# A change to a kernel

A Trainium2 kernel in raw Bass. Each change is traced through the code before it is run; then its result is given, and at the end why.

## The inputs

From the reference program:

~~~python
D_MODEL = 1024
BATCH = 1
SEQ = 1024
DEPTH = 2
DEC_BATCH = 8
DEC_SEQ = 4
PAST_LEN = 256
PAGE_SIZE = 128
N_A_LAYERS = DEPTH // 2
N_B_LAYERS = DEPTH - N_A_LAYERS
D_RNN = D_MODEL
N_RG_BLOCKS = 8
RG_BLOCK = D_RNN // N_RG_BLOCKS
RG_CONV_W = 4
RG_C = 8.0
HEAD_DIM = 64
N_HEADS = D_MODEL // (2 * HEAD_DIM)
D_K = N_HEADS * 2 * HEAD_DIM
D_V = N_HEADS * 2 * HEAD_DIM
ATTN_SCALE = HEAD_DIM ** -0.5
D_FF = 3 * D_MODEL
FFN_CONV_W = 3
N_BUCKETS = 32
MAX_DISTANCE = 128
Q_BLOCK = 128
EPS = 1e-6
NEG_INF = -1e30
kernel_name = 'yoco_rglru_diffattn_step'
~~~

The reference program's inputs, by name, type and shape:

~~~text
x_prompt: float32 [1, 1024, 1024]
x_sample: float32 [8, 4, 1024]
state_rglru_h: float32 [1, 8, 1024]
state_rglru_conv: float32 [1, 8, 3, 1024]
state_ffn_conv: float32 [2, 8, 2, 6144]
cache_k: float32 [20, 128, 8, 2, 64]
cache_v: float32 [20, 128, 8, 128]
page_table: int32 [8, 2]
rel_bias: float32 [32, 8]
norm_mix: float32 [2, 1024]
norm_ffn: float32 [2, 1024]
final_norm: float32 [1024]
rg_w_in: float32 [1, 1024, 2048]
rg_conv_w: float32 [1, 4, 1024]
rg_conv_b: float32 [1, 1024]
rg_w_a: float32 [1, 8, 128, 128]
rg_b_a: float32 [1, 1024]
rg_w_x: float32 [1, 8, 128, 128]
rg_b_x: float32 [1, 1024]
rg_lambda: float32 [1, 1024]
rg_w_out: float32 [1, 1024, 1024]
kv_norm: float32 [1024]
w_kv: float32 [1024, 2048]
attn_w_q: float32 [1, 1024, 1024]
lam_q1: float32 [1, 64]
lam_k1: float32 [1, 64]
lam_q2: float32 [1, 64]
lam_k2: float32 [1, 64]
attn_subln: float32 [1, 128]
attn_w_o: float32 [1, 1024, 1024]
ffn_w_up: float32 [2, 1024, 6144]
ffn_conv_w: float32 [2, 3, 6144]
ffn_conv_b: float32 [2, 6144]
ffn_w_down: float32 [2, 3072, 1024]
~~~

## The kernel

This version passes the check below. Parts that the changes do not touch are left out, as marked.

~~~python
from contextlib import ExitStack
import numpy as np
import concourse.bass as bass
from concourse import mybir
P = 128
D = 1024
KT = D // P
SEQ = 1024
NB, NS = 8, 4
TS = NB * NS
T = SEQ + TS
NCH = 3
# ... lines 13 to 18 left out
HD = 64
# ... lines 20 to 31 left out
F_UNITS = 6 * GROUPS
U_A = U_F0 + F_UNITS
U_O = U_A + 3 * NH
# ... lines 35 to 39 left out
F_ACCS = 12 * GROUPS
A_A = A_F0 + F_ACCS
A_O = A_A + 2
# ... lines 43 to 57 left out
def accs_after():
# ... lines 59 to 71 left out
    out += [A_A + 1, A_A + 2] + [None] * (3 * NH - 2)
# ... lines 73 to 84 left out
NFC = (FW + 1) * 2 * FT
NCOL = C_FW + 2 * NFC
REL0 = SEQ - 1
LINE = SEQ + P
SG = 4
SBB = NB // SG
NKEY = PAST + NS
# ... lines 92 to 98 stand in the diff
    return TILES[g % 8]
# ... lines 100 to 108 stand in the diff
        h, t = divmod(g, 8)
        if 2 <= g < STEPS + 2:
            order += [("w", g - 2, b) for b in range(halves(g - 2))]
        if g < STEPS and t == 2:
            order += [("v", h, 0), ("v", h, 1), ("v", h, 2)]
        if g < STEPS and t in (0, 2, 4):
            order.append((("scores", "weights", "output")[t // 2], h))
# ... lines 116 to 125 left out
def program(nc, I, O, S):
    F32, F32R, I32 = mybir.dt.float32, mybir.dt.float32r, mybir.dt.int32
    ALU, ACT = mybir.AluOpType, mybir.ActivationFunctionType
    X_AXIS = mybir.AxisListType.X
    with ExitStack() as ctx:
# ... lines 131 to 139 left out
        X = sb("x", [P, KT, T])
# ... lines 141 to 170 left out
        RINV = sb("inverse_rms", [P, T])
# ... lines 172 to 184 left out
        LAMV = at("lam_vectors", [P, 4, HD], F32, a0)
        LAMP = at("lam_products", [P, 2, HD], F32, a0 + 1024)
# ... lines 187 to 191 left out
        def region(lo, hi):
            o = [lo]
            def place(name, shape, dt=F32):
                t = at(name, shape, dt, o[0])
                o[0] += (4 * int(np.prod(shape[1:])) + 31) // 32 * 32
                assert o[0] <= hi, name
# ... lines 198 to 201 left out
        QHI, QLO, KHI, KLO = ([] for _ in range(4))
        for p, place in enumerate((xr, yr)):
            for name, hi, lo in (("q", QHI, QLO), ("k", KHI, KLO)):
                hi.append(place(f"{name}_high{p}", [P, SEQ], F32R))
                lo.append(place(f"{name}_low{p}", [P, SEQ], F32R))
        KC = xr("k_pages", [P, NB * NPG, PAGE])
        VC = xr("v_pages", [P, NB * NPG, P])
        RAW = [yr(f"raw{p}", [P, T]) for p in range(2)]
# ... lines 210 to 237 left out
        PS = ctx.enter_context(nc.psum_tensor("psum", [P, 8, 512], F32))
        def sem(name):
            return ctx.enter_context(nc.semaphore(name))
        w_in = [sem("w_in0"), sem("w_in1")]
        w_hi, w_lo = sem("w_hi"), sem("w_lo")
        g_in = [sem("g_in0"), sem("g_in1")]
        g_hi, g_lo = sem("g_hi"), sem("g_lo")
        acc_done = sem("acc_done")
        acc_free = [sem("acc_free0"), sem("acc_free1")]
        sq_done, sum_done, sum_mm, root_done = (
            sem(n) for n in ("sq_done", "sum_done", "sum_mm", "root_done"))
        nhi_done, nlo_done, xn_free, yt_done = (
            sem(n) for n in ("nhi_done", "nlo_done", "xn_free", "yt_done"))
        x_in = [sem(f"x_in{k}") for k in range(KT)]
        c_in, lam_in, tab_in, rst_in, fst_in = (
            sem(n) for n in ("c_in", "lam_in", "tab_in", "rst_in", "fst_in"))
        pool_const, act_const, dve_const, scal_done = (
            sem(n) for n in ("pool_const", "act_const", "dve_const", "scal_done"))
        line_mm, line_read, row_out, line_out = (
            sem(n) for n in ("line_mm", "line_read", "row_out", "line_out"))
        rec_in = sem("rec_in")
        rec_state, rec_tap, rec_used, xc_ready, xch_ready, xcl_ready, gel_ready, s_ready, sqrt_ready, h_done, y_done = (
            sem(n) for n in ("rec_state", "rec_tap", "rec_used", "xc_ready", "xch_ready", "xcl_ready",
                             "gel_ready", "s_ready", "sqrt_ready", "h_done", "y_done"))
        FS = [{n: sem(f"{n}{i}") for n in ("u_state", "u_used", "tap_done", "vc_ready", "gc_ready", "gg_ready",
                                           "hf_ready", "hh_ready", "hl_ready", "tail_out")}
              for i in range(2)]
        x_out, x_back = sem("x_out"), sem("x_back")
# ... lines 266 to 271 stand in the diff
        bias_in = [sem("bias_in0"), sem("bias_in1")]
        s_done, ttr_done, e_done, wc_done = (
            sem(n) for n in ("s_done", "ttr_done", "e_done", "wc_done"))
        osq_done, var_done, std_done, on_done = (
            sem(n) for n in ("osq_done", "var_done", "std_done", "on_done"))
        o_out, o_back = sem("o_out"), [sem(f"o_back{h}") for h in range(NH - 1)]
        pages_in, kc_in, vc_in, sb_in = (sem(n) for n in ("pages_in", "kc_in", "vc_in", "sb_in"))
        mask_in, sb_ready, sexp_done, spn_done, sc1_done, sw_done = (
            sem(n) for n in ("mask_in", "sb_ready", "sexp_done", "spn_done", "sc1_done", "sw_done"))
        osm_done, sosq_done, sostd_done, son_done, osh_done, osl_done = (
            sem(n) for n in ("osm_done", "sosq_done", "sostd_done", "son_done", "osh_done", "osl_done"))
        rg_out = sem("rg_out")
        y_out = sem("y_out")
        dve_step, act_step = sem("dve_step"), sem("act_step")
# ... lines 286 to 291 left out
        def as_acc(line):
            return line.rearrange("p (c t) -> p c t", c=NCH)
        def acc(a):
            s = a % 2
            return PS[:, 3 * s:3 * s + 3, 0:CH]
# ... lines 297 to 303 left out
        def val(base, i=None, m=0):
            return base if i is None else i * m + base
        def wait_acc(eng, a, i=None, m=0):
            eng.wait_ge(acc_done, val(a + 1, i, m))
        def wait_read(eng, a, i=None, m=0):
            eng.wait_ge(acc_free[a % 2], val(a // 2 + 1, i, m // 2))
        def wait_room(eng, a, i=None, m=0):
            if a >= 2:
                wait_read(eng, a - 2, i, m)
        def bank(e):
            return 6 + EV[e] % 2
        def wait_event(eng, *e):
            eng.wait_ge(ev_done, EV[e] + 1)
        def wait_event_read(eng, *e):
            eng.wait_ge(ev_free[EV[e] % 2], EV[e] // 2 + 1)
        def wait_weights_read(eng, g):
# ... lines 320 to 327 stand in the diff
            return 16 * sum(1 for u in range(n % 2, n + 1, 2) if u % 3)
        class Steps:
            def __init__(self, eng, s):
                self.eng, self.s, self.n = eng, s, 0
            def __call__(self, ins):
                ins.then_inc(self.s, 1)
                self.n += 1
                self.eng.wait_ge(self.s, self.n)
        @block.sync
        def _(sp):
            def load_weights(s, u):
                sp.dma_start(WRAW[:, s], I["w"][bass.ds(u, 1)].rearrange("u p k f -> p (u k) f")
                             ).then_inc(w_in[s], 16)
            def pairs(lo, hi):
                for u in range(lo, hi):
                    sp.wait_ge(w_lo, u - 1)
                    load_weights(u % 2, u)
            def load_gates(n):
                if n >= 2:
                    sp.wait_ge(g_lo, n - 1)
                sp.dma_start(GRAW[:, n % 2], I["gates"][n]).then_inc(g_in[n % 2], 16)
            def load_x(k):
                sp.dma_start(X[:, k, :], I["x"][:, k, :]).then_inc(x_in[k], 16)
            load_x(0)
            sp.dma_start(COL[:, :], I["columns"]).then_inc(c_in, 16)
# ... lines 353 to 357 left out
            sp.dma_start(LAMV[:, :, :], I["lam"]).then_inc(lam_in, 16)
            sp.dma_start(TAB[0:BUCKETS, :], I["rel_bias"]).then_inc(tab_in, 16)
            sp.dma_start(HOT[:, :], I["one_hot"]).then_inc(tab_in, 16)
            load_gates(0)
            sp.dma_start(RST[:, :, :, :], I["rg_conv_state"]).then_inc(rst_in, 16)
            sp.dma_start(H0[:, :, :], I["rg_h_state"]).then_inc(rst_in, 16)
# ... lines 364 to 366 left out
            sp.dma_start(FST[:, :, :, :], I["ffn_state"][0]).then_inc(fst_in, 16)
# ... lines 368 to 372 left out
            pairs(U_OUT, U_A)
            def strip(h):
                line = S["line"][h:h + 1, P - 1:P - 1 + P * (LINE - 1)]
                sp.dma_start(BIAS[:, h % 2], line.rearrange("h (p m) -> p (h m)", m=LINE - 1)[:, 0:SEQ]
                             ).then_inc(bias_in[h % 2], 16)
            def sample_bias(h):
                for r in range(NS):
                    off = REL0 - PAST - r
                    sp.dma_start(SBI[r:P:NS, TS:SCOLS + NS],
                                 S["row"][h:h + 1, off:off + NKEY].to_broadcast([P // NS, NKEY])
                                 ).then_inc(sb_in, 16)
            def key_pages(h):
                for c in range(NB * NPG):
                    sp.dma_start(KC[:, c], I["cache_k"][bass.ds(page[c], 1), :, h:h + 1, :].rearrange(
                        "n d h s -> d (n h s)")).then_inc(kc_in, 16)
            def value_pages(h):
                for c in range(NB * NPG):
                    sp.dma_start(VC[:, c], I["cache_v"][bass.ds(page[c], 1), :, h:h + 1, :].rearrange(
                        "n s h e -> s (n h e)")).then_inc(vc_in, 16)
            pairs(U_A, U_A + 2)
            sp.wait_ge(line_out, 16)
            strip(0)
            strip(1)
            sample_bias(0)
            sp.dma_start(PT[:, :], I["page_table"]).then_inc(pages_in, 16)
            sp.dma_start(SMK[:, :], I["sample_rows"]).then_inc(mask_in, 16)
            pairs(U_A + 2, U_A + 4)
            sp.wait_ge(pages_in, 16)
# ... lines 401 to 406 stand in the diff
            for h in range(NH):
                for n in (3 * h + 5, 3 * h + 6):
                    if n < 3 * NH:
                        pairs(U_A + n, U_A + n + 1)
                if h + 1 < NH:
                    wait_event(sp, "scores", h)
                    key_pages(h + 1)
                    wait_event_read(sp, "scores", h)
                    sample_bias(h + 1)
                if 3 * h + 7 < 3 * NH:
                    pairs(U_A + 3 * h + 7, U_A + 3 * h + 8)
                if h + 1 < NH:
                    wait_event(sp, "output", h)
                    value_pages(h + 1)
                if 0 < h < NH - 1:
                    sp.wait_ge(ttr_done, 16 * h)
                    strip(h + 1)
            pairs(U_O, U_O + 2)
            sp.wait_ge(chunk_done, PRODUCTS // KT)
            for h in range(NH - 1):
                sp.wait_ge(o_out, 16 * (h + 1))
                sp.dma_start(XNL[:, h, 0:SEQ].bitcast(F32), S["o"][:, h, :]).then_inc(o_back[h], 16)
                if h == NH - 3:
                    wait_event(sp, "output", NH - 1)
                    sp.wait_ge(s_done, 16 * (NH - 1))
                    sp.wait_ge(x_out, 16)
                    sp.dma_start(X[:, :, :], S["x"]).then_inc(x_back, 16)
            pairs(U_O + 2, NU)
            for k in range(KT):
                sp.wait_ge(yt_done, k + 1)
                sp.dma_start(O["y"][:, k, :], Y[:, k, :]).then_inc(y_out, 16)
            sp.wait_ge(y_out, 16 * KT)
            sp.wait_ge(rg_out, 32)
            for s in range(2):
                sp.wait_ge(kv_out[s], outs_by(3 * NH - 2 + s))
                sp.wait_ge(FS[s]["tail_out"], 16)
        @block.gpsimd
        def _(pool):
# ... lines 445 to 448 left out
            pool.affine_select(out=IDENT[:, :], in_=IDENT[:, :], compare_op=ALU.not_equal, fill=1.0,
                               base=0, pattern=[[-1, P]], channel_multiplier=1).then_inc(pool_const, 1)
            def split(u, used, i=None, m=0, stride=0):
                s = u % 2
                if used:
                    pool.wait_ge(acc_done, val(used, i, stride))
                pool.wait_ge(w_in[s], val(16 * (u // 2 + 1), i, 8 * m))
                pool.tensor_scalar(WHI[:, s], WRAW[:, s], 1.0, 0.0, ALU.mult, ALU.add
                                   ).then_inc(w_hi, 1)
                pool.wait_ge(w_hi, val(u + 1, i, m))
                pool.tensor_tensor(WLO[:, s], WRAW[:, s], WHI[:, s].bitcast(F32), ALU.subtract
                                   ).then_inc(w_lo, 1)
            def straight(lo, hi):
                for u in range(lo, hi):
# ... lines 463 to 498 left out
            def split_scaled(n):
                u = U_A + n
                s = u % 2
                if n < 4:
                    pool.wait_ge(acc_done, AFTER[u - 2])
                else:
                    pool.wait_ge(chunk_done, 3 * (n - 3))
                pool.wait_ge(w_in[s], 16 * (u // 2 + 1))
                gain = C_GKV if n % 3 else C_GMIX1
                pool.tensor_tensor(WRAW[:, s], WRAW[:, s],
                                   COL[:, gain:gain + KT].unsqueeze(2).to_broadcast([P, KT, P]),
                                   ALU.mult).then_inc(w_gain, 1)
                pool.wait_ge(w_gain, n + 1)
                pool.tensor_scalar(WHI[:, s], WRAW[:, s], 1.0, 0.0, ALU.mult, ALU.add
                                   ).then_inc(w_hi, 1)
                pool.wait_ge(w_hi, u + 1)
                pool.tensor_tensor(WLO[:, s], WRAW[:, s], WHI[:, s].bitcast(F32), ALU.subtract
                                   ).then_inc(w_lo, 1)
            def low_qk(n):
                h, k = divmod(n, 3)
                hi, lo = ((QHI, QLO), (KHI, KLO))[k]
# ... lines 520 to 530 stand in the diff
                    low_qk(n)
            for n in (3 * NH - 2,):
                if n % 3 < 2:
                    low_qk(n)
            for j in range(2):
                pool.wait_ge(chunk_done, 3 * (3 * NH + j - 3))
                split(U_O + j, 0)
# ... lines 538 to 540 left out
        def _(pe):
            def product(s, k, a, hi, lo, start, stop, whi=WHI, wlo=WLO):
                for w, r, first, final in ((whi, hi, True, False), (wlo, hi, False, False),
                                           (whi, lo, False, True)):
# ... lines 545 to 549 left out
            def unit(u, a, i=None, m=0, stride=0, lows=None, release=False):
                pe.wait_ge(w_lo, val(u + 1, i, m))
                wait_room(pe, a, i, stride)
                for k in range(KT):
                    if lows is not None:
                        pe.wait_ge(nlo_done, lows + k + 1)
                    last = product(u % 2, k, a, XNH[:, k, :], XNL[:, k, :], k == 0, k == KT - 1)
                    if release and k < KT - 1:
                        last.then_inc(xn_free, 1)
                last.then_inc(acc_done, 1)
# ... lines 560 to 586 left out
            def first(j, ks):
                for k in ks:
                    pe.wait_ge(nlo_done, k + 1)
# ... lines 590 to 603 left out
            unit(unit_gate(0), acc_gate(0))
            diag(0)
            unit(unit_rec(2), acc_rec(2))
            diag(1)
            for n in range(3, KT):
                unit(unit_rec(n), acc_rec(n))
                unit(unit_gate(n - 2), acc_gate(n - 2))
                diag(n - 1)
            unit(unit_gate(KT - 2), acc_gate(KT - 2))
            diag(KT - 1)
            unit(unit_gate(KT - 1), acc_gate(KT - 1), release=True)
            for k in range(KT):
                pe.wait_ge(nlo_done, KT + k + 1)
# ... lines 617 to 623 left out
            for i in range(0, KT // 2 - 2):
                for s in range(2):
                    unit(U_OUT + 2 + s, A_OUT + 2 + s, i, 2, 2)
            unit(U_OUT + KT - 2, A_OUT + KT - 2)
            unit(U_OUT + KT - 1, A_OUT + KT - 1, release=True)
            def ffn(l, u0, a0, lows, norm):
                def up(u, a, i=None, lows=None):
                    for j in range(4):
                        unit(u + j, a + j, i, 12, 24, lows if j == 0 else None)
                        if lows is not None and j == 0:
                            norm_sum(norm)
                def down(u, a, g, i=None):
                    pe.wait_ge(FS[l]["hl_ready"], val(2 * g + 2, i, 4))
                    for o in range(KT):
                        s = (u + o // 4) % 2
                        if o % 4 == 0:
                            pe.wait_ge(w_lo, val(u + o // 4 + 1, i, 12))
# ... lines 641 to 648 left out
                    for g in range(2):
                        up(u0 + 4 + 6 * g, up_acc(a0, g + 1, 0), i)
                        down(u0 + 8 + 6 * g, down_acc(a0, g, 0), g, i)
                g = GROUPS - 1
                u = u0 + 4 + 6 * (g - 1)
                up(u, up_acc(a0, g, 0))
                down(u + 4, down_acc(a0, g - 1, 0), g - 1)
# ... lines 656 to 663 stand in the diff
                    q, k = divmod(j, KT)
                    m, c = divmod(q, NCH)
                    if j == 0:
                        wait_read(pe, A_A)
                    if q >= 2 and k == 0:
                        pe.wait_ge(raw_done, q - 1)
                    if c == 0 and k == 0:
                        pe.wait_ge(w_lo, U_A + 2 + m + 1)
                    s, cols = (U_A + m) % 2, slice(c * CH, (c + 1) * CH)
                    pe.matmul(PS[:, q % 2, 0:CH], WHI[:, s, k, :], XNH[:, k, cols],
                              start=(k == 0), stop=False)
                    pe.matmul(PS[:, q % 2, 0:CH], WLO[:, s, k, :], XNH[:, k, cols],
                              start=False, stop=False)
                    last = pe.matmul(PS[:, q % 2, 0:CH], WHI[:, s, k, :], XNL[:, k, cols],
                                     start=False, stop=(k == KT - 1))
                    if k == KT - 1:
                        last.then_inc(chunk_done, 1)
                pos[0] = min(pos[0] + n, PRODUCTS)
# ... lines 682 to 685 left out
            def scores(g):
# ... lines 687 to 689 left out
                if t == 0:
                    pe.wait_ge(qkl_done, 2 * h + 2)
                if g:
                    pe.wait_ge(ttr_done, 2 * g)
                for b in range(0, n, 512):
                    w = min(512, n - b)
                    for j, (q, k) in enumerate(((QHI, KHI), (QLO, KHI), (QHI, KLO))):
                        for c in range(2):
                            rows = slice(c * HD, (c + 1) * HD)
# ... lines 699 to 721 left out
            def turn_values(h):
                n = 3 * h + 2
                wait_raw(pe, n)
                for half in range(2):
                    z = open_event("v", h, half)
                    for b in range(4):
                        j = 4 * half + b
                        last = pe.transpose(PS[:, z, b * P:(b + 1) * P],
                                            RAW[n % 2][:, j * P:(j + 1) * P], IDENT[:, :])
                    last.then_inc(ev_done, 1)
                z = open_event("v", h, 2)
                pe.transpose(PS[0:TS, z, 0:P], RAW[n % 2][:, SEQ:T], IDENT[:, :]).then_inc(ev_done, 1)
# ... lines 734 to 785 left out
            def project(ks):
                for k in ks:
                    pe.wait_ge(nlo_done, 4 * KT + k + 1)
                    for j in range(2):
                        if k == 0:
                            pe.wait_ge(w_lo, U_O + j + 1)
                        last = product(j, k, A_O + j, XNH[:, k, :], XNL[:, k, :], k == 0, k == KT - 1)
                        if k == KT - 1:
                            last.then_inc(acc_done, 1)
            fill(LEAD)
# ... lines 796 to 807 stand in the diff
                    sample_weights(h)
                if t == 4:
                    sample_output(h)
                if t == 5:
# ... lines 812 to 818 stand in the diff
            values(STEPS - 3)
            pe.wait_ge(sosq_done, 1)
            z = open_event("squares")
            pe.matmul(PS[:, z, 0:NH * TS], ONES[:, :], OSQ[:, :, :].rearrange("p h t -> p (h t)"),
                      start=True, stop=True).then_inc(ev_done, 1)
            turn_weights(STEPS - 1)
            pe.wait_ge(raw_done, PRODUCTS // KT)
# ... lines 826 to 835 left out
            for s in range(2, KT):
                unit(U_O + s, A_O + s, release=(s == KT - 1))
# ... lines 838 to 843 left out
        def _(act):
            step = Steps(act, act_step)
            def square(r, k):
                if k >= 2:
                    act.wait_ge(sum_done, KT * r + k - 1)
                act.activation(Z[k % 2][:, 0:T], X[:, k, :], ACT.Square).then_inc(sq_done, 1)
            def high(gain, k):
                act.activation(XNH[:, k, :], X[:, k, :], ACT.Copy, scale=col(gain + k)
                               ).then_inc(nhi_done, 1)
            def root(r):
                act.wait_ge(sum_mm, r + 1)
                act.activation(RINV[:, 0:SEQ].rearrange("p (b t) -> p b t", b=2), PS[:, 6:8, :],
                               ACT.Sqrt, bias=EPSC[:, :], scale=1.0 / D).then_inc(root_done, 1)
                act.activation(RINV[:, SEQ:T], PS[:, 2, CH:CH + TS], ACT.Sqrt, bias=EPSC[:, :],
# ... lines 858 to 870 left out
            act.activation(CARRY[:, 10:11], EPSC[:, :], ACT.Copy)
            def raw(n):
                act.wait_ge(sum_done, KT)
                wait_acc(act, acc_rec(n))
                act.activation(as_acc((Z[1], Z[3])[n][:, 0:T]), acc(acc_rec(n)), ACT.Copy
                               ).then_inc(acc_free[acc_rec(n) % 2], 1)
            def bias_line():
                act.wait_ge(line_mm, 1)
                act.activation(BLN[:, 0:SEQ].rearrange("h (c n) -> h c n", c=2), PS[0:NH, 6:8, :],
                               ACT.Copy, scale=-1.0).then_inc(line_read, 1)
                act.wait_ge(line_read, 1)
                act.wait_ge(dve_const, 3)
                act.dma_start(S["row"], BLN[:, :]).then_inc(row_out, 16)
# ... lines 884 to 899 left out
            def tap(n):
                act.wait_ge(rec_used, n + 1)
                act.activation(samples(Z[4], RW - 1)[:, :, 0:RW - 1], RST[:, n], ACT.Copy
# ... lines 903 to 911 left out
            def xc_high(n):
# ... lines 913 to 915 left out
                act.activation(XCH[:, :], XCS[n % 2][:, 0:T], ACT.Copy).then_inc(xch_ready, 1)
# ... lines 917 to 920 left out
            def recurrence(n):
# ... lines 922 to 924 left out
                act.activation(as_acc(Z[6][:, 0:T]), acc(acc_diag(n)), ACT.Tanh, scale=0.5,
                               bias=HBA[:, n:n + 1]).then_inc(acc_free[acc_diag(n) % 2], 1)
                wait_acc(act, acc_diag(n) + 1)
                act.wait_ge(h_done, n + 1)
                act.activation(as_acc(Z[1][:, 0:T]), acc(acc_diag(n) + 1), ACT.Tanh, scale=0.5,
                               bias=HBX[:, n:n + 1]).then_inc(acc_free[(acc_diag(n) + 1) % 2], 1)
# ... lines 931 to 939 left out
            def y_high(k):
                act.wait_ge(y_done, k + 1)
                act.wait_ge(xn_free, k + 1) if k < KT - 1 else wait_acc(act, acc_gate(KT - 1))
                act.activation(XNH[:, k, :], Y[:, k, :], ACT.Copy).then_inc(nhi_done, 1)
# ... lines 944 to 962 left out
            act.dma_start(S["line"].rearrange("h (p i) -> p h i", p=P),
                          S["row"].unsqueeze(0).to_broadcast([P, NH, LINE])).then_inc(line_out, 16)
            act.dma_start(O["rg_conv"], RTAIL[:, :, :, :]).then_inc(rg_out, 16)
            act.dma_start(O["rg_h"], HTAIL[:, :, :]).then_inc(rg_out, 16)
            def ffn(l, a0):
                q = FS[l]
                TMP = (Z[6], Z[3])
                def up(g, i=None):
                    for t in range(2):
                        f = 2 * g + t
                        for v in range(2):
                            n = 2 * f + v
                            if n >= 2:
                                act.wait_ge(q["u_used"], val(n - 1, i, 8))
# ... lines 977 to 979 left out
                            act.activation(samples(Z[4 + v], FW - 1)[:, :, 0:FW - 1], src, ACT.Copy
# ... lines 981 to 983 left out
                            act.wait_ge(q["u_state"], val(n + 1, i, 8))
                            if f:
                                act.wait_ge(q["gc_ready" if v else "vc_ready"], val(f, i, 4))
# ... lines 987 to 990 left out
                            act.activation(TMP[v][:, 0:m], Z[4 + v][:, 0:m], ACT.Identity,
                                           scale=w0, bias=wb).then_inc(q["tap_done"], 1)
                        act.wait_ge(q["gc_ready"], val(f + 1, i, 4))
                        act.activation(Z[1][:, 0:T], Z[1][:, 0:T], ACT.Gelu_apprx_tanh
                                       ).then_inc(q["gg_ready"], 1)
                        act.wait_ge(q["hf_ready"], val(f + 1, i, 4))
                        if g >= 2:
                            wait_acc(act, down_acc(a0, g - 2, KT - 1), i, 24)
                        act.activation(HHI[:, f % 4, :], Z[2][:, 0:T], ACT.Copy
# ... lines 1000 to 1004 left out
                        up(g, i)
                up(GROUPS - 1)
                act.wait_ge(q["u_used"], 4 * GROUPS)
                act.dma_start(O["ffn_conv"][l], FTAIL[:, :, :, :]).then_inc(q["tail_out"], 16)
            norm_after_units(1, A_OUT, C_GFFN0, 0)
            act.wait_ge(fst_in, 16)
            ffn(0, A_F0)
# ... lines 1012 to 1021 stand in the diff
                if h >= 2:
                    act.wait_ge(s_done, 16 * (h - 1))
                elif h == 0:
                    act.wait_ge(x_out, 16)
                act.activation((QHI, KHI)[k][h % 2][:, :], RAW[n % 2][:, 0:SEQ], ACT.Copy
                               ).then_inc(qkh_done, 1)
            def sample_queries(h):
# ... lines 1029 to 1032 left out
                for c in range(2):
                    q = slice(c * HD, (c + 1) * HD)
                    for bb in range(SBB):
                        o = bb * (P + NS) + 8 * c
                        new = RAW[3 * h % 2][q, SEQ + bb * SG * NS:SEQ + (bb + 1) * SG * NS]
                        last = act.activation(
                            QP[q, o:o + P].rearrange("p (j y) -> p j y", j=SG)[:, :, 0:NS],
                            new.rearrange("p (j s) -> p j s", j=SG), ACT.Copy)
                last.then_inc(qs_done, 1)
            def keys_out(h):
                n = 3 * h + 1
                act.dma_start(O["k"][:, h, :], RAW[n % 2][:, :]).then_inc(kv_out[n % 2], 16)
                if h:
                    wait_event(act, "scores", h - 1)
                act.activation(KS[:, :], RAW[n % 2][:, SEQ:T], ACT.Copy).then_inc(ks_done, 1)
            def values_out(h):
                n = 3 * h + 2
                wait_raw(act, n)
                act.dma_start(O["v"][:, h, :], RAW[n % 2][:, :]).then_inc(kv_out[n % 2], 16)
                for half in range(2):
                    wait_event(act, "v", h, half)
                    act.activation(V[h % 2][:, 4 * half:4 * half + 4, :].rearrange("p t e -> p (t e)"),
                                   PS[:, bank(("v", h, half)), :], ACT.Copy
# ... lines 1056 to 1059 left out
                act.activation(VS[0:TS, :], PS[0:TS, bank(("v", h, 2)), 0:P], ACT.Copy
                               ).then_inc(ev_free[EV["v", h, 2] % 2], 1)
            def weights_back(g):
# ... lines 1063 to 1065 left out
                for half in range(halves(g)):
                    e = ("w", g, half)
                    wait_event(act, *e)
                    lo, hi = 512 * half, min(n, 512 * half + 512)
                    act.activation(WTS[g % 2][:, lo:hi], PS[:, bank(e), 0:hi - lo], ACT.Copy
# ... lines 1071 to 1088 left out
            def output_back(h, half):
# ... lines 1090 to 1093 left out
                act.activation(OTB[:, 512 * half:512 * (half + 1)], PS[:, bank(e), :], ACT.Copy,
                               scale=SUBG[:, :]).then_inc(ev_free[EV[e] % 2], 1)
                if half == 1:
                    wait_event_read(act, "ot", h, 0)
                    wait_event_read(act, "ot", h, 1)
                    act.dma_start(S["o"][:, h, :], OTB[:, :]).then_inc(o_out, 16)
# ... lines 1100 to 1103 left out
            def sample_second(h):
# ... lines 1105 to 1108 left out
                for g in range(NPG + 1):
                    rows = TS if g == 0 else P
                    out = SCN[:, :] if g == 0 else SC1[:, g - 1, :]
                    act.activation(out.rearrange("p (j r) -> p j r", j=SG),
                                   PS[0:rows, bank(e), g * P:(g + 1) * P].rearrange(
                                       "p (j r) -> p j r", j=SG)[:, :, 8:16], ACT.Copy
                                   ).then_inc(sc1_done, 1)
            def sample_back(h):
# ... lines 1117 to 1120 left out
                act.activation(SOUT[:, :, :].rearrange("p b e -> p (b e)"), PS[:, bank(e), 0:SBB * P],
                               ACT.Copy).then_inc(ev_free[EV[e] % 2], 1)
            def high_o(h):
                act.wait_ge(o_back[h], 16)
                act.activation(XNH[:, h, 0:SEQ], XNL[:, h, 0:SEQ].bitcast(F32), ACT.Copy
# ... lines 1126 to 1171 left out
            act.activation(XNH[:, :, SEQ:T], OSM[:, :, :], ACT.Copy, scale=SUBG[:, :]
# ... lines 1173 to 1177 left out
            for half in range(2):
                e = ("ot", NH - 1, half)
                wait_event(act, *e)
                act.activation(XNH[:, NH - 1, 512 * half:512 * (half + 1)], PS[:, bank(e), :], ACT.Copy,
# ... lines 1182 to 1191 left out
        def _(dve):
            step = Steps(dve, dve_step)
            MUL, ADD, SUB = ALU.mult, ALU.add, ALU.subtract
# ... lines 1195 to 1208 left out
            def evac_line(a, line, hist, i=None, m=0):
# ... lines 1210 to 1212 left out
                dve.tensor_tensor(line[:, hist:hist + c2].rearrange("p (c t) -> p c t", c=2),
                                  PS[:, b:b + 2, 0:CH],
                                  RINV[:, 0:c2].rearrange("p (c t) -> p c t", c=2), MUL)
                dve.tensor_tensor(line[:, hist + c2:hist + SEQ], PS[:, b + 2, 0:left],
                                  RINV[:, c2:SEQ], MUL)
                dve.tensor_tensor(samples(line, hist)[:, :, hist:hist + NS],
                                  PS[:, b + 2, left:CH].rearrange("p (b s) -> p b s", b=NB),
                                  RINV[:, SEQ:T].rearrange("p (b s) -> p b s", b=NB), MUL
                                  ).then_inc(acc_free[a % 2], 1)
            def evac(a, line, i=None, m=0):
                wait_acc(dve, a, i, m)
                dve.tensor_tensor(as_acc(line), acc(a), as_acc(RINV[:, :]), MUL
                                  ).then_inc(acc_free[a % 2], 1)
            def add_square(r, k):
                dve.wait_ge(sq_done, KT * r + k + 1)
# ... lines 1228 to 1233 left out
            def low(m, gain, k):
                dve.wait_ge(nhi_done, KT * m + k + 1)
                dve.scalar_tensor_tensor(XNL[:, k, :], X[:, k, :], col(gain + k),
                                         XNH[:, k, :].bitcast(F32), MUL, SUB).then_inc(nlo_done, 1)
            def inverse(r):
                dve.wait_ge(root_done, 2 * r + 2)
                step(dve.reciprocal(RINV[:, :], RINV[:, :]))
            def low_plain(done, k):
                dve.wait_ge(nhi_done, done + k + 1)
                dve.tensor_tensor(XNL[:, k, :], X[:, k, :], XNH[:, k, :].bitcast(F32), SUB
                                  ).then_inc(nlo_done, 1)
            def add_to_x(a, k, i=None, m=0, tm=0):
                wait_acc(dve, a, i, m)
                x = X[:, k, :] if not tm else tile(X, k, i, tm)
                dve.tensor_tensor(as_acc(x), acc(a), as_acc(x), ADD).then_inc(acc_free[a % 2], 1)
# ... lines 1249 to 1278 left out
            step(dve.tensor_tensor(NLAM[:, 2:3], NLAM[:, 1:2], NLAM[:, 0:1], SUB))
            step(dve.tensor_scalar(NLAM[:, 3:4], NLAM[:, 2:3], LAM_INIT, None, SUB))
            inverse(0)
            dve.wait_ge(rst_in, 32)
            REC, TI, SQ, A_, S_, G_ = Z[4], Z[1], Z[2], Z[3], Z[6], Z[5]
            def scaled_line(n):
                src = (TI, A_)[n]
                wait_read(dve, acc_rec(n))
                dve.tensor_tensor(REC[:, RW - 1:RW - 1 + SEQ], src[:, 0:SEQ], RINV[:, 0:SEQ], MUL)
                dve.tensor_tensor(samples(REC, RW - 1)[:, :, RW - 1:RW - 1 + NS],
                                  src[:, SEQ:T].rearrange("p (b s) -> p b s", b=NB),
                                  RINV[:, SEQ:T].rearrange("p (b s) -> p b s", b=NB), MUL
# ... lines 1291 to 1305 left out
            def xc_low(n):
                dve.wait_ge(xch_ready, n + 1)
                dve.tensor_tensor(XCL[:, :], XCS[n % 2][:, 0:T], XCH[:, :].bitcast(F32), SUB
                                  ).then_inc(xcl_ready, 1)
            def gate(n):
                if n:
                    dve.wait_ge(y_done, n)
                evac(acc_gate(n), G_[:, 0:T])
# ... lines 1314 to 1338 left out
            def y_low(k):
                dve.wait_ge(nhi_done, KT + k + 1)
                dve.tensor_tensor(XNL[:, k, :], Y[:, k, :], XNH[:, k, :].bitcast(F32), SUB
                                  ).then_inc(nlo_done, 1)
# ... lines 1343 to 1371 left out
            def norm_after_units(r, a0, m, gain):
# ... lines 1373 to 1380 left out
                inverse(r)
            norm_after_units(1, A_OUT, 2, C_GFFN0)
            def ffn(l, a0):
                q = FS[l]
                TMP = (Z[6], Z[3])
                def taps(g, t, v, i):
                    c = C_FW + l * NFC + v * FT + 2 * g + t
                    return [col(c + j * 2 * FT, None if i is None else i * 4) for j in range(FW + 1)]
                def arrived(g, t, v, i):
                    n = 2 * (2 * g + t) + v
                    if n >= 2:
# ... lines 1392 to 1398 stand in the diff
                    elif f:
                        dve.wait_ge(q["hf_ready"], val(f, i, 4))
                def tails(g, t, v, i):
                    c = v * FT + 2 * g + t
                    at_ = slice(c, c + 1) if i is None else bass.ds(i * 4 + c, 1)
                    src = Z[4 + v]
                    dve.tensor_copy(FTAIL[:, at_, 0, :].rearrange("p a s -> p (a s)"),
                                    src[:, SEQ:SEQ + FW - 1])
                    dve.tensor_copy(FTAIL[:, at_, 1:NB + 1, :].rearrange("p a b s -> p (a b) s"),
                                    samples(src, FW - 1)[:, :, NS:NS + FW - 1]
# ... lines 1409 to 1414 stand in the diff
                    tails(g, t, v, i)
                def gated(f, i):
                    dve.wait_ge(q["vc_ready"], val(f + 1, i, 4))
                    if f:
                        dve.wait_ge(q["hl_ready"], val(f, i, 4))
                    dve.wait_ge(q["gg_ready"], val(f + 1, i, 4))
                    dve.tensor_tensor(Z[2][:, 0:T], Z[0][:, 0:T], Z[1][:, 0:T], MUL
                                      ).then_inc(q["hf_ready"], 1)
                def low_h(f, i):
                    dve.wait_ge(q["hh_ready"], val(f + 1, i, 4))
                    dve.wait_ge(q["hf_ready"], val(f + 1, i, 4))
                    dve.tensor_tensor(HLO[:, f % 4, :], Z[2][:, 0:T], HHI[:, f % 4, :].bitcast(F32),
                                      SUB).then_inc(q["hl_ready"], 1)
                def group(g, i=None):
                    f = 2 * g
                    def outs(lo, hi):
                        if g:
                            for o in range(lo, hi):
                                add_to_x(down_acc(a0, g - 1, o), o, i, 24)
                    convolved(g, 0, 0, i)
                    convolved(g, 0, 1, i)
                    gated(f, i)
# ... lines 1437 to 1445 stand in the diff
                    gated(f + 1, i)
                    outs(3, 4)
                    low_h(f + 1, i)
                    outs(4, KT)
                step(dve.memset(Z[4][:, 0:FW - 1], 0.0))
                step(dve.memset(Z[5][:, 0:FW - 1], 0.0))
                group(0)
                for i in range(0, (GROUPS - 2) // 2):
                    group(1, i)
                    group(2, i)
                group(GROUPS - 1)
            ffn(0, A_F0)
            for k in range(KT):
                add_to_x(down_acc(A_F0, GROUPS - 1, k), k)
                if k:
                    low_plain(3 * KT, k - 1)
# ... lines 1462 to 1479 stand in the diff
                    dve.wait_ge(qkl_done, 2 * h + 1)
                    dve.wait_ge(qs_done, h + 1)
                elif k == 1:
                    dve.wait_ge(qkl_done, 2 * h + 2)
                    dve.wait_ge(ks_done, h + 1)
                    dve.wait_ge(kv_out[n % 2], outs_by(n - 2))
                else:
# ... lines 1487 to 1489 left out
            def evac_chunks(upto):
                for q in range(taken[0], upto):
                    m, c = divmod(q, NCH)
                    n = m + 2
                    cols = slice(c * CH, (c + 1) * CH)
                    if c == 0:
                        line_free(n)
                    dve.wait_ge(chunk_done, q + 1)
                    if n % 3 == 0:
                        dve.scalar_tensor_tensor(RAW[n % 2][:, cols], PS[:, q % 2, 0:CH], -HD ** -0.5,
                                                 RINV[:, cols], MUL, MUL).then_inc(raw_done, 1)
                    else:
# ... lines 1502 to 1507 stand in the diff
                if g >= 16 and g % 8 == 0:
                    wait_event(dve, "ot", h - 2, 1)
                e = EV["o", g]
                dve.tensor_copy(OQ[:, h % 2, i, :], PS[:, 6 + e % 2, 0:P]).then_inc(ev_free[e % 2], 1)
            def biased(g):
                h, t = divmod(g, 8)
                n = (tile_of(g) + 1) * P
# ... lines 1515 to 1602 left out
            def low_o(h):
                dve.wait_ge(nhi_done, 4 * KT + h + 1)
                dve.tensor_tensor(XNL[:, h, 0:SEQ], XNL[:, h, 0:SEQ].bitcast(F32),
                                  XNH[:, h, 0:SEQ].bitcast(F32), SUB).then_inc(nlo_done, 1)
            for g in range(STEPS):
                h, t = divmod(g, 8)
                if g >= 4:
                    output_rows(g - 4)
                if t == 1:
                    sample_biased(h)
                if t == 3:
                    sample_combined(h)
# ... lines 1615 to 1621 stand in the diff
                    sample_biases(h)
                if t == 2:
                    sample_normalized(h)
                if h and t == 4:
                    variance(h - 1)
                if h and t == 5:
                    scaled(h - 1)
# ... lines 1629 to 1635 stand in the diff
            combine(STEPS - 1)
            output_rows(STEPS - 3)
            wait_event_read(dve, "squares")
            step(dve.reciprocal(OSQ[:, :, :], OSQ[:, :, :]))
            dve.tensor_tensor(OSM[:, :, :], OSM[:, :, :], OSQ[:, :, :], MUL).then_inc(son_done, 1)
            dve.wait_ge(osh_done, 1)
            dve.scalar_tensor_tensor(XNL[:, :, SEQ:T], OSM[:, :, :], SUBG[:, :],
                                     XNH[:, :, SEQ:T].bitcast(F32), MUL, SUB).then_inc(osl_done, 1)
# ... lines 1644 to 1648 left out
            for half in range(2):
# ... lines 1650 to 1652 left out
                dve.scalar_tensor_tensor(XNL[:, NH - 1, cols], PS[:, 6 + e % 2, :], SUBG[:, :],
                                         XNH[:, NH - 1, cols].bitcast(F32), MUL, SUB
# ... lines 1655 to 1657 left out
            dve.memset(CARRY[:, 6:7], 0.0).then_inc(nlo_done, 1)
# ... lines 1659 to 1664 left out
            inverse(4)
            for k in range(KT):
                dve.scalar_tensor_tensor(Y[:, k, :], X[:, k, :], col(C_GOUT + k), RINV[:, :],
# ... lines 1668 to 1705 left out
def kernel(x_prompt, x_sample, state_rglru_h, state_rglru_conv, state_ffn_conv, cache_k, cache_v,
# ... lines 1707 to 1732 left out
    inputs = {
# ... lines 1734 to 1737 left out
        "lam": np.broadcast_to(lam, (P, 4, HD)),
# ... lines 1739 to 1751 left out
    I = {k: nc.dram_tensor(f"in_{k}", v.shape, dt.from_np(v.dtype), kind="ExternalInput").ap()
         for k, v in inputs.items()}
    O = {k: nc.dram_tensor(f"out_{k}", s, dt.float32, kind="ExternalOutput").ap()
         for k, s in _OUTPUTS.items()}
    S = {k: nc.dram_tensor(f"scratch_{k}", s, dt.float32, kind="Internal").ap()
         for k, s in {"x": (P, KT, T), "row": (NH, LINE), "line": (NH, P * LINE),
                       "o": (P, NH, SEQ)}.items()}
    program(nc, I, O, S)
# ... lines 1760 to 1768 left out
    return (c(y[:SEQ].reshape(1, SEQ, D)), c(y[SEQ:].reshape(NB, NS, D)),
            c(h[None, :1]), c(rc[None, :1]), c(fc[:, :1]),
            c(k[:SEQ].reshape(1, SEQ, NH, 2, HD)), c(v[:SEQ].reshape(1, SEQ, NH, 2 * HD)),
            c(h[None, 1:]), c(rc[None, 1:]), c(fc[:, 1:]),
            c(k[SEQ:].reshape(NB, NS, NH, 2, HD)), c(v[SEQ:].reshape(NB, NS, NH, 2 * HD)))
~~~

## The check

Each version is built for the chip and then run in the instruction-level simulator with its race detector on. The run must end, and the outputs must be finite and agree with the reference within bounds. A version can fail by a data race, a semaphore race, a deadlock, NaN or inf, wrong values, a read of memory that it has not written, or a refusal by the build. The simulator fills memory that was never written with NaN and refuses most reads of bytes that still belong to an earlier tile.

## Change 1, to the kernel above

~~~diff
--- before.py
+++ after.py
@@ -92,7 +92,8 @@
 SCOLS = TS + PAST
 TILES = (0, 7, 1, 6, 2, 5, 3, 4)
 STEPS = NH * 8
-LEAD = 16
+LEAD = 24
+FIRST = 28
 RATE = 9
 PRODUCTS = (3 * NH - 2) * NCH * KT
 def tile_of(g):
@@ -100,9 +101,11 @@
 def halves(g):
     return tile_of(g) // 4 + 1
 def filled(g):
-    return min(LEAD + RATE * (g + 1), PRODUCTS)
+    return LEAD if g < 0 else FIRST if g == 0 else min(16 + RATE * (g + 1), PRODUCTS)
+def portion(g):
+    return (filled(g) - filled(g - 1)) // 3
 def chunks_by(g, more):
-    return min(LEAD + RATE * g + more, PRODUCTS) // KT
+    return (filled(g - 1) + more) // KT
 def ring_order():
     order = []
     for g in range(STEPS + 3):
@@ -266,6 +269,7 @@
         w_gain = sem("w_gain")
         chunk_done, raw_done = sem("chunk_done"), sem("raw_done")
         qkh_done, qkl_done = sem("qkh_done"), sem("qkl_done")
+        q0_ready = sem("q0_ready")
         q_zero, qs_done, ks_done = sem("q_zero"), sem("qs_done"), sem("ks_done")
         kv_out = [sem("kv_out0"), sem("kv_out1")]
         ev_done, ev_free = sem("ev_done"), [sem("ev_free0"), sem("ev_free1")]
@@ -320,8 +324,10 @@
             for b in range(halves(g)):
                 wait_event_read(eng, "w", g, b)
         def wait_raw(eng, n):
-            if n < 2:
-                wait_read(eng, A_A + n)
+            if n == 0:
+                eng.wait_ge(q0_ready, 1)
+            elif n == 1:
+                wait_read(eng, A_A + 1)
             else:
                 eng.wait_ge(raw_done, 3 * (n - 1))
         def outs_by(n):
@@ -401,6 +407,8 @@
             page = [sp.value_load(PT[0:1, c:c + 1], min_val=0, max_val=NPOOL - 1)
                     for c in range(NB * NPG)]
             sp.wait_ge(x_out, 16)
+            sp.wait_ge(sq_done, 3 * KT)
+            sp.wait_ge(nlo_done, 4 * KT)
             key_pages(0)
             value_pages(0)
             pairs(U_A + 4, U_A + 5)
@@ -520,11 +528,8 @@
                 pool.wait_ge(qkh_done, 2 * h + k + 1)
                 pool.tensor_tensor(lo[h % 2][:, :], RAW[n % 2][:, 0:SEQ], hi[h % 2][:, :].bitcast(F32),
                                    ALU.subtract).then_inc(qkl_done, 1)
-            for n in range(3):
+            for n in range(4):
                 split_scaled(n)
-            low_qk(0)
-            low_qk(1)
-            split_scaled(3)
             for n in range(2, 3 * NH - 2):
                 split_scaled(n + 2)
                 if n % 3 < 2:
@@ -656,8 +661,8 @@
                 down(u + 6, down_acc(a0, g, 0), g)
             ffn(0, U_F0, A_F0, 2 * KT, 1)
             unit(U_A, A_A, lows=3 * KT)
+            unit(U_A + 1, A_A + 1)
             norm_sum(2)
-            unit(U_A + 1, A_A + 1)
             pos = [0]
             def fill(n):
                 for j in range(pos[0], min(pos[0] + n, PRODUCTS)):
@@ -796,12 +801,12 @@
             for g in range(STEPS):
                 h, t = divmod(g, 8)
                 scores(g)
-                fill(RATE // 3)
+                fill(portion(g))
                 if g >= 2:
                     turn_weights(g - 2)
                 if t == 2:
                     turn_values(h)
-                fill(RATE // 3)
+                fill(portion(g))
                 if t == 0:
                     sample_scores(h)
                 if t == 2:
@@ -812,7 +817,7 @@
                     sample_turn(h)
                 if g >= 3:
                     values(g - 3)
-                fill(RATE - 2 * (RATE // 3))
+                fill(filled(g) - filled(g - 1) - 2 * portion(g))
                 if h and t >= 6:
                     turn_output(h - 1, t - 6)
             turn_weights(STEPS - 2)
@@ -1012,10 +1017,12 @@
             for k in range(KT):
                 wait_read(act, down_acc(A_F0, GROUPS - 1, k))
                 act.activation(XNH[:, k, :], X[:, k, :], ACT.Copy).then_inc(nhi_done, 1)
+            act.dma_start(S["x"], X[:, :, :]).then_inc(x_out, 16)
             for k in range(KT):
                 square(2, k)
+            wait_acc(act, A_A)
+            act.activation(as_acc(RAW[0][:, :]), acc(A_A), ACT.Copy).then_inc(acc_free[A_A % 2], 1)
             root(2)
-            act.dma_start(S["x"], X[:, :, :]).then_inc(x_out, 16)
             def high_qk(n):
                 h, k = divmod(n, 3)
                 wait_raw(act, n)
@@ -1392,7 +1399,8 @@
                         dve.wait_ge(q["u_used"], val(n - 1, i, 8))
                     a = up_acc(a0, g, 2 * t + v)
                     evac_line(a, Z[4 + v], FW - 1, i, 24)
-                    dve.wait_ge(q["tap_done"], val(n + 1, i, 8))
+                def tapped(g, t, v, i):
+                    dve.wait_ge(q["tap_done"], val(2 * (2 * g + t) + v + 1, i, 8))
                     f = 2 * g + t
                     if v:
                         dve.wait_ge(q["vc_ready"], val(f + 1, i, 4))
@@ -1409,6 +1417,7 @@
                                     ).then_inc(q["u_used"], 1)
                 def convolved(g, t, v, i):
                     arrived(g, t, v, i)
+                    tapped(g, t, v, i)
                     w = taps(g, t, v, i)
                     conv_first(Z[4 + v], TMP[v], w, None, FW - 1)
                     conv_last(Z[4 + v], TMP[v], Z[v], w, FW - 1, q["gc_ready" if v else "vc_ready"])
@@ -1437,9 +1446,10 @@
                     low_h(f, i)
                     convolved(g, 1, 0, i)
                     arrived(g, 1, 1, i)
+                    outs(0, 1)
+                    tapped(g, 1, 1, i)
                     w = taps(g, 1, 1, i)
                     conv_first(Z[5], TMP[1], w, None, FW - 1)
-                    outs(0, 1)
                     conv_last(Z[5], TMP[1], Z[1], w, FW - 1, q["gc_ready"])
                     tails(g, 1, 1, i)
                     outs(1, 3)
@@ -1462,18 +1472,23 @@
             low_plain(3 * KT, KT - 1)
             for k in range(KT):
                 add_square(2, k)
-            inverse(2)
             dve.wait_ge(FS[0]["tail_out"], 16)
-            wait_acc(dve, A_A)
-            dve.scalar_tensor_tensor(as_acc(RAW[0][:, :]), acc(A_A), -HD ** -0.5, as_acc(RINV[:, :]),
-                                     MUL, MUL).then_inc(acc_free[A_A % 2], 1)
-            evac(A_A + 1, RAW[1][:, :])
             dve.memset(QP[:, :], 0.0).then_inc(q_zero, 1)
             dve.memset(VS[:, :], 0.0).then_inc(q_zero, 1)
             dve.memset(SWN[:, :], 0.0).then_inc(q_zero, 1)
             dve.wait_ge(mask_in, 16)
             step(dve.scalar_tensor_tensor(CROW[:, :], SMK[:, TS + 1:TS + 2], NLAM[:, 3:4],
                                           SMK[:, TS:TS + 1], MUL, ADD))
+            inverse(2)
+            wait_read(dve, A_A)
+            dve.scalar_tensor_tensor(RAW[0][:, :], RAW[0][:, :], -HD ** -0.5, RINV[:, :], MUL, MUL
+                                     ).then_inc(q0_ready, 1)
+            evac(A_A + 1, RAW[1][:, :])
+            def low_first(n):
+                hi, lo = ((QHI, QLO), (KHI, KLO))[n]
+                dve.wait_ge(qkh_done, n + 1)
+                dve.tensor_tensor(lo[0][:, :], RAW[n][:, 0:SEQ], hi[0][:, :].bitcast(F32), SUB
+                                  ).then_inc(qkl_done, 1)
             def line_free(n):
                 h, k = divmod(n - 2, 3)
                 if k == 0:
@@ -1502,6 +1517,9 @@
                         dve.tensor_tensor(RAW[n % 2][:, cols], PS[:, q % 2, 0:CH], RINV[:, cols], MUL
                                           ).then_inc(raw_done, 1)
                 taken[0] = max(taken[0], upto)
+            for n in range(2):
+                low_first(n)
+                evac_chunks(n + 1)
             def output_rows(g):
                 h, i = g // 8, tile_of(g)
                 wait_event(dve, "o", g)
@@ -1615,7 +1633,7 @@
                 if t == 6:
                     sample_rows(h)
                 biased(g)
-                evac_chunks(chunks_by(g, RATE // 3))
+                evac_chunks(chunks_by(g, portion(g)))
                 if g:
                     combine(g - 1)
                 if t == 0:
@@ -1629,7 +1647,7 @@
                 if g == STEPS - 2:
                     wait_event_read(dve, "turned", NH - 1)
                     dve.memset(CARRY[:, 5:6], 0.0).then_inc(osm_done, 1)
-                evac_chunks(chunks_by(g, 2 * (RATE // 3)))
+                evac_chunks(chunks_by(g, 2 * portion(g)))
                 if g >= STEPS - 6:
                     low_o(g - (STEPS - 6))
             output_rows(STEPS - 4)
~~~

### Trace

1. The hunks in order.
 - Constants: `LEAD` 16 to 24, new `FIRST = 28`, `filled`, `portion`, `chunks_by` set the product counts and the chunk evacuation points.
 - New semaphore `q0_ready`; `wait_raw` uses it for n = 0.
 - SP: two more waits before `key_pages(0)`.
 - Pool: `low_qk(0)` and `low_qk(1)` leave; four `split_scaled` run in a row.
 - PE: `norm_sum(2)` moves behind `unit(U_A + 1, A_A + 1)`; `fill` sizes change.
 - ACT: the DMA of `X` moves ahead of the squares; a copy of `acc(A_A)` into `RAW[0]` is added before `root(2)`.
 - DVE: `tapped` splits off `arrived`, and `outs(0, 1)` moves up; memsets and `CROW` precede `inverse(2)`; `RAW[0]` is scaled in place; `low_first` and `evac_chunks(1)`, `evac_chunks(2)` precede the main loop.

2. Product counts. `filled(-1)=24`, `filled(0)=28`, `filled(1)=34`, `filled(2)=43`. Portions: 1 at g=0 (fills 1, 1, 2), 2 at g=1 (2, 2, 2), 3 at g=2 (3, 3, 3). From g=2 on, `filled(g-1) = 16 + 9g` equals the old expression; at the end both stop at PRODUCTS = 22*24 = 528.
 Is a chunk asked for too early? g=0 asks (24+1)//8 = 3 and 26//8 = 3; the lead holds 24 products. g=1 asks 30//8 = 3 and 32//8 = 4; 28+4 = 32 products stand before the third fill. The counts agree.

3. Can the longer lead hang? Product 16 (q=2, k=0) waits for `raw_done` 1, and product 24 (q=3) for 2. DVE issues `evac_chunks(1)` and `evac_chunks(2)` before the loop, on `chunk_done` 1 and 2, which need only products 0 to 15. Product 32 (q=4) waits for `raw_done` 3, from `evac_chunks(3)` at g=0. That follows `biased(0)`, fed by `scores(0)`, which PE issues before product 32. `line_free(2)` needs `qkl_done` 1 and `qs_done` 1; the first comes from `low_first(0)`, the second from `sample_queries(0)`. The ACT call order there is left out, but the printed bodies show no dependence on later DVE chunks. No printed cycle.

4. Is `qkl_done` safe with two producers? DVE raises it to 2. Pool's first increment is `low_qk(3)`, behind `qkh_done` 3, hence ACT's `wait_raw(3)`, `raw_done` 6. DVE's sixth chunk comes after both `low_first` increments in its FIFO. The producers are ordered.

5. `RAW` lines. ACT writes `RAW[0]`; DVE does `wait_read(dve, A_A)` before scaling it, and increments `q0_ready`; ACT's `high_qk(0)` waits for it. `low_first(n)` waits `qkh_done`, so DVE's own earlier writes of `RAW[0]` and `RAW[1]` reach it through ACT. RINV is closed by the `step` of `inverse(2)`. The operands are fp32 SBUF, legal on DVE.

6. The storage of X. Does the early DMA read a finished X? `wait_read(act, down_acc(A_F0, GROUPS - 1, k))` for every k precedes it. X is overwritten by `key_pages(0)`: SP now has `x_out` 16, `sq_done` 24 and `nlo_done` 32, so the DMA, squares and low parts have finished reading. `high_qk(0)` waits for `x_out`, and through `q0_ready` for DVE's reads. This closes.

7. FFN. `outs(0, 1)` now precedes `tapped(g, 1, 1, i)`. It waits for the first down product of group g-1, whose room on PE needs up accumulator 2 of group g read; `convolved(g, 1, 0, i)` did that. Increments of `acc_free` keep their order. `tapped` carries both removed waits. No cycle.

8. Pool and SP. `split_scaled(2)` and `(3)` wait for `acc_done` A_A+1 and A_A+2, both independent of the low parts. The SMK load precedes `pairs(U_A + 2, U_A + 4)`, so `mask_in` before `inverse(2)` depends on finished FFN work, `line_out` and the loads of the first two A units, not on later A units.
 Aliases of QP, VS, SWN and FTAIL are left out, so the moved memsets and ACT's missing `tail_out` wait cannot be judged.

9. PSUM around the new copy. `fill` writes banks 0 and 1 and guards them with `wait_read(pe, A_A)`, so A_A is the even accumulator: banks 0, 1, 2, columns 0 to 351 (CH = 1056/3 = 352). `root` reads `PS[:, 6:8, :]` and `PS[:, 2, CH:CH + TS]`, so the norm sum lands in banks 6, 7 and in columns 352 to 383 of bank 2.
 Previously the reader of A_A was DVE behind `inverse(2)`, itself behind `root_done`, `sum_mm` and the norm sum: ordered.
 Now ACT reads bank 2 after only `wait_acc(act, A_A)`. PE goes on to `unit(U_A + 1, A_A + 1)` (banks 3 to 5) and then `norm_sum(2)`, which writes bank 2.

10. Does anything order that write against the copy? The body of `norm_sum` is left out, but it cannot have waited for A_A to be read: in the passing code that read came after root(2), which waits for `sum_mm`, so such a wait would have hung. It can wait for `sum_done` from `add_square(2, 7)`, fed by `sq_done`. ACT increments that before the copy, so it gives no order. `wait_room` for A_A+1 looks at A_A-1 only. In the other direction ACT waits for `sum_mm` only in `root(2)`, after the copy.
 So PE's write of bank 2 and ACT's read of bank 2, over the same partitions, are unordered. The bytes are disjoint, but the Trainium skill's PSUM page says that a PE write and a ScalarE read of one bank and quadrant collide at disjoint columns too, and that the guard goes by bank.

11. Likely timing: the copy can start after square 7, for about 186 + 0.833*1056 = 1066 ns by the ScalarE page. The final `add_square` on DVE takes about (1056+151)/0.96 = 1257 ns before the norm sum may start. Overlap is therefore narrow or absent in a timed run; only an ordering check is sure to see it. `raw(n)` in the first layer copies an accumulator in a similar way, but its order with `norm_sum(0)` is left out.

12. Weighing. Deadlock, counts, semaphore order and values close on the printed lines. The remaining fault is the bank 2 conflict between ACT's new `acc(A_A)` copy and the moved `norm_sum(2)`; no printed semaphore orders them. A check that goes only by bytes or actual overlap could let it pass, so the forecast of a PSUM data race is moderate.

Verdict before the run: it fails with a data race (chance of passing: 47 in 100).

### Result

The version failed with a data race.

~~~text
PsumBankConflict: PSUM bank conflict (core 0): PE WRITE(psum) and the earlier Activation READ(psum) both use PSUM bank 2, partitions 0-31, and nothing orders them: the earlier instruction is Activation instruction #290 and engine PE is only synchronized with Activation instructions through #289.
Prior Instruction I-20932 : ACT Activation wait:S[acc_done]>=185 out=[dt.float32@raw0_107_set:[[1056, 128], [1, 1056]]] in=[dt.float32@psum_set:[[4096, 128], [512, 3], [1, 352]], 0, 1, 0] func=ActivationFunctionType.Copy  update:S[acc_free0]++1
Current Instruction I-10292 :  PE Matmult out=[dt.float32@psum_set+1376:[[4096, 128], [1, 32]]] in=[dt.float32@line2_77_set+1024:[[1088, 128], [1, 32]], dt.float32@ones_57_set:[[128, 128], [1, 128]]] start_tensor_calc=True stop_tensor_calc=True tile_size=(128, 128) tile_position=(0, 0)  update:S[sum_mm]++1
~~~

## Trying a fix

Steps 9 and 10 found this fault: instruction #290 is ACT's `acc(A_A)` copy, and I-10292 is the matmul of `norm_sum(2)` at byte 1376, column 344 of bank 0's numbering only if bytes were columns of four: 1376 counts elements, 2*512 + 352, bank 2. PE needs that copy's `acc_free0` increment.

~~~diff
--- before.py
+++ after.py
@@ -663,4 +663,5 @@
             unit(U_A, A_A, lows=3 * KT)
             unit(U_A + 1, A_A + 1)
+            wait_read(pe, A_A)
             norm_sum(2)
             pos = [0]
~~~

The wait puts the norm sum behind ACT's copy, which needs only `unit(U_A, A_A)` and the squares, so PE cannot block its own release. `root(2)` still follows `sum_mm`. The later wait inside `fill` is unchanged. The remaining risk is a fault that this message hid: the aliases of `QP`, `VS` and `SWN`, whose memsets moved, are left out, as is any storage shared by `RAW[0]` and `FTAIL`. The order itself closes, so passing is likely. Chance of passing: 77 in 100.

The patched version passed the check.

The pass confirms that `wait_read(pe, A_A)` orders the pair; the patched version was not run on a chip. It cures the fault and gives up overlap of the copy with the norm sum. Placing the copy behind `root(2)`, which waits for `sum_mm`, would order it too. "at byte 1376" is false: 1376 counts elements. "needs only" is false: ACT's queue first waits for `down_acc` reads. Tying I-10292 to the left-out body is an inference.

## Why change 1 failed

The Trainium skill's PSUM page decides the case: two engines are kept apart by bank and quadrant, so disjoint columns do not help. Before the change DVE read A_A behind `inverse(2)`, which waits for `root_done`, set by the root of the same norm sum; so the matmul came first.

On a chip the PSUM page gives a `PSUM_COLLISION` error and wrong data when a TensorE write and a ScalarE read of one bank and quadrant overlap, disjoint columns included. Nothing prevents that overlap, though whether timing brings it about is not run.

The trace in hindsight. The forecast of the trace was right, and steps 9 and 10 decided it: they named the bank, the columns and the two instructions' owners before the run. Recounted: 24, 28, 34, 43 products, 22*24 = 528, 1056/3 = 352, and copy time 186 + 0.833*1056, about 1066 ns, all hold. Step 11's suggestion that a timed run may show no overlap is an estimate, not run; the checker objected on order alone. Step 10 inferred from the old order what the omitted `norm_sum` body could not wait for, and the message confirms that nothing in it covered the copy. Step 8 left the aliases of QP, VS, SWN and FTAIL open, and step 3 the ACT call order; the patched version keeps those lines, so its simulator run found no fault there, on that schedule.

To carry over. When a PSUM read moves to another engine or ahead of a wait, look for every access by another engine to the same bank and 32-partition quadrant, columns apart included, and find what now orders the two engines.
